# A change to a kernel

A Trainium2 kernel in Tile. Each change is traced through the code before it is run; then its result is given, and at the end why.

## The inputs

From the reference program:

~~~python
D_MODEL = 2048
BATCH = 1
SEQ = 512
DEPTH = 1
POOL_WINDOWS = (2, 4, 8, 16)
POOL_GROUPS = 4
POOL_GROUP_DIM = D_MODEL // 16
POOL_WIDTH = POOL_GROUPS * POOL_GROUP_DIM
GDN_HEAD_DIM = 128
GDN_HEADS = (3 * D_MODEL // 8) // GDN_HEAD_DIM
GDN_WIDTH = GDN_HEADS * GDN_HEAD_DIM
GDN_CONV = 4
GDN_CHUNK = 64
LRU_BLOCK_DIM = 128
LRU_WIDTH = D_MODEL - POOL_WIDTH - GDN_WIDTH
LRU_BLOCKS = LRU_WIDTH // LRU_BLOCK_DIM
LRU_CONV = 4
LRU_C = 8.0
IN_SIZES = (POOL_WIDTH, GDN_WIDTH, GDN_WIDTH, GDN_WIDTH, GDN_WIDTH, GDN_HEADS, GDN_HEADS, LRU_WIDTH, LRU_WIDTH)
IN_COLS = POOL_WIDTH + 4 * GDN_WIDTH + 2 * GDN_HEADS + 2 * LRU_WIDTH
D_FF = 3 * D_MODEL
FFN_CONV = 3
EPS = 1e-6
kernel_name = 'hymba_pool_gdn_rglru_convffn'
_drawn_inputs = setup_inputs
def setup_inputs(seed: int = 0) -> dict:
    key = jax.random.key(seed)
    ks = jax.random.split(key, 24)
    f32 = jnp.float32
    L = DEPTH
    nrm = lambda k, shape, sc: jax.random.normal(k, shape, f32) * sc
    gain = lambda k, shape: 1.0 + 0.02 * jax.random.normal(k, shape, f32)
    dt = jnp.exp(jax.random.uniform(ks[8], (L, GDN_HEADS), f32, np.log(1e-3), np.log(1e-1)))
    a0 = jax.random.uniform(ks[17], (L, LRU_WIDTH), f32, 0.9, 0.999) ** (1.0 / LRU_C)
    return {
        'x': nrm(ks[0], (BATCH, SEQ, D_MODEL), 1.0),
        'norm1_w': gain(ks[1], (L, D_MODEL)),
        'w_in': nrm(ks[2], (L, D_MODEL, IN_COLS), D_MODEL ** -0.5),
        'pool_w': nrm(ks[3], (L, POOL_GROUPS, POOL_GROUP_DIM, POOL_GROUP_DIM), POOL_GROUP_DIM ** -0.5),
        'pool_b': nrm(ks[4], (L, POOL_GROUPS, POOL_GROUP_DIM), 0.01),
        'pool_scale': 0.5 + 0.05 * jax.random.normal(ks[5], (L, POOL_WIDTH), f32),
        'gdn_conv_w': nrm(ks[6], (L, GDN_CONV, 3 * GDN_WIDTH), GDN_CONV ** -0.5),
        'gdn_a_log': jnp.log(jax.random.uniform(ks[7], (L, GDN_HEADS), f32, 1.0, 16.0)),
        'gdn_dt_bias': dt + jnp.log(-jnp.expm1(-dt)),
        'gdn_norm_w': gain(ks[9], (L, GDN_HEAD_DIM)),
        'lru_conv_w': nrm(ks[10], (L, LRU_CONV, LRU_WIDTH), LRU_CONV ** -0.5),
        'lru_conv_b': nrm(ks[11], (L, LRU_WIDTH), 0.01),
        'lru_wa': nrm(ks[12], (L, LRU_BLOCKS, LRU_BLOCK_DIM, LRU_BLOCK_DIM), LRU_BLOCK_DIM ** -0.5),
        'lru_ba': nrm(ks[13], (L, LRU_WIDTH), 0.01),
        'lru_wx': nrm(ks[14], (L, LRU_BLOCKS, LRU_BLOCK_DIM, LRU_BLOCK_DIM), LRU_BLOCK_DIM ** -0.5),
        'lru_bx': nrm(ks[15], (L, LRU_WIDTH), 0.01),
        'lru_lambda': jnp.log(a0 / (1.0 - a0)),
        'w_out': nrm(ks[16], (L, D_MODEL, D_MODEL), D_MODEL ** -0.5),
        'norm2_w': gain(ks[18], (L, D_MODEL)),
        'ffn_up': nrm(ks[19], (L, D_MODEL, 2 * D_FF), D_MODEL ** -0.5),
        'ffn_conv_w': nrm(ks[20], (L, FFN_CONV, D_FF), FFN_CONV ** -0.5),
        'ffn_down': nrm(ks[21], (L, D_FF, D_MODEL), D_FF ** -0.5),
        'final_norm_w': gain(ks[22], (D_MODEL,)),
    }
def setup_inputs(seed=0):
    import zlib
    import numpy as np
    out = dict(_drawn_inputs(seed))
    spreads = {}
    factors = {'norm1_w': 3.662,
     'pool_b': 64.0,
     'gdn_norm_w': 6.837,
     'lru_conv_b': 2.936,
     'lru_ba': 64.0,
     'lru_bx': 64.0,
     'norm2_w': 11.508,
     'final_norm_w': 7.944,
     'pool_scale': 6.437}
    for name, (base, spread) in spreads.items():
        noise = np.random.default_rng([zlib.crc32(name.encode()), seed]).standard_normal(out[name].shape)
        drawn = base * np.exp(spread * noise) if base else spread * noise
        out[name] = __import__('jax').numpy.asarray(drawn.astype(out[name].dtype))
    for name, factor in factors.items():
        out[name] = (out[name] * factor).astype(out[name].dtype)
    return out
~~~

## The kernel

This version passes the check below. Parts that the changes do not touch are left out, as marked.

~~~python
from contextlib import ExitStack
import numpy as np
import concourse.bass as bass
import concourse.tile as tile
from concourse import mybir
F32 = mybir.dt.float32
F32R = mybir.dt.float32r
BF16 = mybir.dt.bfloat16
I32 = mybir.dt.int32
AF = mybir.ActivationFunctionType
ALU = mybir.AluOpType
AX = mybir.AxisListType
PSUM = bass.MemoryType.PSUM
DRAM = bass.MemoryType.DRAM
P = 128
S = 512
D = 2048
KT = D // P
NC = S // P
H = 6
# ... lines 21 to 23 left out
NFF = 48
EPS = 1e-6
NT = 11
NW = 4
# ... lines 28 to 42 left out
UNITS = [(_k, _i, COL0[_k] + P * _i) for _k, _i in ORDER]
NU = len(UNITS)
KORDER = [0, 1, 2, 3] + [10 + i for i in range(6)] + [4 + i for i in range(6)]
HT, HK = S // 2, KT // 2
BLOCKS, SUMS = ["a11", "a12", "a22"], ["s3", "s1", "s2", "s4"]
DORD = [d + 8 * i for d in range(8) for i in range(2)]
G = 2
# ... lines 50 to 58 left out
class Body:
    def __init__(self, tc, io):
        self.tc, self.nc, self.io = tc, tc.nc, io
        self.now, self.cos, self.polling = 0.0, [], False
# ... lines 63 to 124 left out
        pt = self.aux.tile([P, S], F32, tag="aux", name=f"ps_{tag}")
# ... lines 126 to 133 left out
        ps = self.aux.tile([P, S], F32, tag="aux", name=f"{tag}_ps")
        for c in range(n):
            self.mm_s(ps[:, c * P:(c + 1) * P], rt[:, c:c + 1].broadcast_to([P, P]), self.ident)
        nc.scalar.copy(out=out, in_=ps[:, 0:n * P])
        self.rtok = rt
    def prep(self, src, name, pre="w"):
        nc = self.nc
        raw = self.wp.tile([P, 1024], F32, tag="raw", name=f"raw_{name}", bufs=3)
        nc.sync.dma_start(out=raw, in_=src)
        pool, n = (self.wp, NW) if pre == "w" else (self.wd, ND)
        hi = pool.tile([P, 1024], F32R, tag=pre + "hi", name=f"hi_{name}", bufs=n)
        lo = pool.tile([P, 1024], F32R, tag=pre + "lo", name=f"lo_{name}", bufs=n)
        nc.scalar.copy(out=hi, in_=raw)
        nc.vector.tensor_tensor(out=lo, in0=raw, in1=hi.bitcast(F32), op=ALU.subtract)
        return hi, lo
# ... lines 149 to 152 left out
    def mm3(self, ps, hi, lo, sl, a, b, start, stop):
        nc = self.nc
        nc.tensor.matmul(ps, hi[:, sl], a, start=start, stop=False)
        nc.tensor.matmul(ps, hi[:, sl], b, start=False, stop=False)
        nc.tensor.matmul(ps, lo[:, sl], a, start=False, stop=stop)
    def gemm(self, units, ah, al, before=None):
        for kt in range(KT):
# ... lines 160 to 162 left out
            for ps, wts in units:
                hi, lo = wts[kt // 8]
                self.mm3(ps, hi, lo, sl, ah[kt], al[kt], kt == 0, kt == KT - 1)
                self.step(3 * T_R)
    def prm(self, name, i=0):
        return self.prmt[:, COL[name] + i:COL[name] + i + 1]
    def square_into(self, ssum, x, pool, d, tag, bufs, eng):
# ... lines 170 to 173 left out
        sq = pool.tile([P, ssum.shape[1]], F32, tag=tag, name=f"sq{d}", bufs=bufs)
        nc.scalar.activation(sq, x, AF.Square)
        eng.tensor_tensor(out=ssum, in0=ssum, in1=sq, op=ALU.add)
    def split(self, x, n, name, scale=None):
        nc = self.nc
        h = self.ap_.tile([P, S], F32R, tag=f"ah{n}", name=f"{name}h{n}")
        l = self.ap_.tile([P, S], F32R, tag=f"al{n}", name=f"{name}l{n}")
        if scale is None:
            nc.scalar.copy(out=h, in_=x)
            nc.vector.tensor_tensor(out=l, in0=x, in1=h.bitcast(F32), op=ALU.subtract)
        else:
            nc.scalar.activation(h, x, AF.Copy, scale=scale)
            nc.vector.scalar_tensor_tensor(out=l, in0=x, scalar=scale, in1=h.bitcast(F32),
                                           op0=ALU.mult, op1=ALU.subtract)
        return h, l
    def run(self):
        tc, nc, io = self.tc, self.nc, self.io
        with ExitStack() as ctx:
            pool = lambda name, **k: ctx.enter_context(tc.tile_pool(name=name, **k))
            self.cp = cp = pool("const", bufs=1)
            self.sm = pool("small", bufs=1)
            self.wp = pool("wts", bufs=1)
            self.ap_ = pool("acts", bufs=1)
            self.mm = pool("mm", bufs=4, space=PSUM)
            self.aux = pool("aux", bufs=4, space=PSUM)
            self.dr = pool("scratch", bufs=1, space=DRAM)
            ctx.enter_context(tc.manual_schedule(engines=MANUAL))
            self.prmt = cp.tile([P, NPRM], F32, name="prmt")
            cst = cp.tile([P, 4, P], F32, name="cst")
            self.ident, self.upper, self.mask, self.ones = (cst[:, i, :] for i in range(4))
            self.cst = cst
            self.in_phase()
            self.out_phase()
    def psum(self, name):
        return self.mm.tile([P, S], F32, tag="mm", name=name)
    def auxt(self, name):
        return self.aux.tile([P, NC, P], F32, tag="aux", name=name)
    def tmp(self, name, shape=None, dt=F32):
        return self.tp.tile(shape or [P, S], dt, tag="t", name=name, bufs=NT)
    def parts(self, x, hi, lo):
        self.nc.scalar.copy(out=hi, in_=x)
        self.nc.vector.tensor_tensor(out=lo, in0=x, in1=hi.bitcast(F32), op=ALU.subtract)
    def in_phase(self):
        tc, nc, io = self.tc, self.nc, self.io
        with ExitStack() as ctx:
# ... lines 219 to 231 left out
            ssum = self.tmp("ssum1")
            psab = self.psum("psab")
            first = [self.psum("ps_f0"), self.psum("ps_f1")]
# ... lines 235 to 261 left out
            for kt in range(KT):
# ... lines 263 to 274 left out
                for u in range(2):
                    hi, lo = wts[u][kt // 8]
# ... lines 277 to 289 left out
            for n in range(2, NU):
                ps = self.psum(f"ps_u{n}")
                self.gemm([(ps, wts.pop(n))], ah, al)
                if n + 2 < NU:
                    wts[n + 2] = self.prep_unit(io["w_in"][n + 2], f"in{n + 2}")
                else:
                    out_w[n + 2 - NU] = [self.prep_half(io["w_out"][DORD[n + 2 - NU]], 0, f"o{n + 2 - NU}")]
# ... lines 297 to 303 left out
            for d in range(2):
                out_w[d].append(self.prep_half(io["w_out"][DORD[d]], 1, f"o{d}"))
            self.ah, self.al = [], []
            def take(kt):
                for n in range(len(self.ah), min(KT, kt + 3)):
# ... lines 309 to 312 left out
                    h, l = self.split(self.y[k], n, "y")
                    self.ah.append(h)
                    self.al.append(l)
# ... lines 316 to 318 left out
            self.out_w = [None, None] + [self.prep_unit(io["w_out"][DORD[d]], f"o{d}") for d in (2, 3)]
    def start(self, n, ps):
        kind, i, _ = UNITS[n]
# ... lines 322 to 339 left out
    def conv(self, x1, out, wname, i, K, bias=None):
        nc = self.nc
        w = lambda k: self.prm(wname, i * K + k)
        if bias is None:
            nc.scalar.activation(out, x1, AF.Copy, scale=w(K - 1))
        else:
            nc.scalar.activation(out, x1, AF.Identity, bias=bias, scale=w(K - 1))
        for d in range(1, K):
            nc.vector.scalar_tensor_tensor(out=out[:, d:], in0=x1[:, :S - d], scalar=w(K - 1 - d), in1=out[:, d:],
                                           op0=ALU.mult, op1=ALU.add)
    def gdn_gates(self, ssum, psab):
        nc, g1, io = self.nc, self.g1, self.io
        n = NC * H
        sel = g1.tile([P, 12], F32, name="sel")
        nc.sync.dma_start(out=sel, in_=io["sel"])
        hb = g1.tile([P, 2, H], F32, name="hb")
        nc.sync.dma_start(out=hb, in_=io["hb"].broadcast_to([P, 2, H]))
        abT = self.tmp("abT")
        nc.scalar.copy(out=abT, in_=psab)
        yield 1.5
        yield from self.token_rstd(ssum, g1, "n1", self.rstd)
        self.norm_ready = True
        pst = self.aux.tile([P, S], F32, tag="aux", name="ps_ab")
        for c in range(NC):
            nc.tensor.matmul(pst[:, c * 12:(c + 1) * 12], abT[:, c * P:(c + 1) * P], sel, start=True, stop=True)
            self.now += 0.43
# ... lines 366 to 368 left out
        t3 = lambda nm: g1.tile([P, NC, H], F32, name=nm)
        f2 = lambda t: t.rearrange("p c h -> p (c h)")
        beta, g, x, ea = t3("beta"), t3("g"), t3("gx"), g1.tile([P, 1, H], F32, name="ea")
        nc.vector.tensor_tensor(out=x, in0=ab[:, :, 0:H], in1=hb[:, 1:2, :].broadcast_to([P, NC, H]), op=ALU.add)
        nc.scalar.activation(beta, ab[:, :, H:2 * H], AF.Sigmoid)
        nc.scalar.activation(ea, hb[:, 0:1, :], AF.Exp)
        self.softplus(g1, f2(g), f2(x), n, "spg")
        nc.vector.scalar_tensor_tensor(out=g, in0=g, scalar=-1.0, in1=ea.broadcast_to([P, NC, H]),
                                       op0=ALU.mult, op1=ALU.mult)
        yield 17.0
        psg = self.aux.tile([P, S], F32, tag="aux", name="ps_g")
        nc.tensor.matmul(psg[:, 0:n], self.upper, f2(g), start=True, stop=True)
        nc.tensor.matmul(psg[:, n:2 * n], self.ones, f2(g), start=True, stop=True)
        self.now += 0.9
        G = g1.tile([P, 2, NC, H], F32, name="G")
        nc.vector.tensor_copy(G.rearrange("p a c h -> p (a c h)"), psg[:, 0:2 * n])
        eG = g1.tile([P, 2, NC, H], F32, name="eG")
        nc.scalar.activation(eG.rearrange("p a c h -> p (a c h)"), G.rearrange("p a c h -> p (a c h)"), AF.Exp)
        eD = t3("eD")
        nc.vector.tensor_tensor(out=eD, in0=G[:, 1], in1=G[:, 0], op=ALU.subtract)
# ... lines 389 to 391 left out
        self.gg, self.G, self.eGl, self.eG, self.neG, self.eD, self.beta = g, G[:, 0], eG[:, 1], eG[:, 0], neG, eD, beta
# ... lines 393 to 396 left out
    def gdn_front(self, kind, h, ps):
# ... lines 398 to 422 left out
        sq = self.tmp(f"sq_{kind}{h}", [P, NC, P])
        ss = gp.tile([P, NC], F32, tag=f"ss_{kind}", name=f"ss_{kind}{h}", bufs=2)
        for c in range(NC):
            nc.scalar.activation(sq[:, c, :], tok[:, c, :], AF.Square, accum_out=ss[:, c:c + 1])
        nc.vector.tensor_scalar(ss, ss, EPS, None, op0=ALU.add)
# ... lines 428 to 436 left out
            at = gp.tile([P, NC, P], F32, tag="at", name=f"at{h}", bufs=2)
# ... lines 438 to 453 left out
        for c in range(NC):
            nc.vector.scalar_tensor_tensor(out=ft[:, c, :], in0=pg[:, c, :], scalar=self.G[:, c, h:h + 1],
                                           in1=self.mask, op0=ALU.subtract, op1=ALU.min)
# ... lines 457 to 463 left out
        nc.scalar.copy(out=kbT, in_=pk)
# ... lines 465 to 474 left out
    def gdn_pair(self, p):
# ... lines 476 to 489 left out
        for j in range(31):
# ... lines 491 to 494 left out
            nc.gpsimd.tensor_tensor(out=tl[:, j + 1:32, 0:j + 1], in0=tl[:, j + 1:32, 0:j + 1], in1=t,
                                    op=ALU.subtract)
# ... lines 497 to 513 left out
    def tri_inverse(self, h, LT, T, TT):
        nc = self.nc
        for lev in (32, 64):
            px = self.auxt(f"ps_x{h}_{lev}")
            for c in range(NC):
                self.mm_s(px[:, c, :], LT[:, c, :], T[:, c, :])
            X = self.tmp(f"X{h}_{lev}", [P, NC, P])
            nc.scalar.copy(out=X, in_=px)
            yield 5.0
            py = self.auxt(f"ps_yt{h}_{lev}")
# ... lines 524 to 535 left out
    def gdn_scan(self, h):
# ... lines 537 to 539 left out
        TT, at, kbT, bv, kd, qT = hd["TT"], hd["at"], hd["kbT"], hd["bv"], hd["kd"], hd["q"]
        o = self.tmp(f"o{h}", [P, NC, P])
        mo = gp.tile([P, NC], F32, tag="mo", name=f"mo{h}", bufs=2)
        sq = self.tmp(f"sqo{h}", [P, NC, P])
        st = None
        small = lambda tag, nm: self.tp.tile([P, P], F32, tag=tag, name=nm, bufs=3 if tag == "st" else 2)
        for c in range(NC):
            if c == 0:
                r = bv[:, 0, :]
            else:
                a = self.auxt(f"ps_s{h}_{c}")
                self.mm_s(a[:, 0, :], kbT[:, c, :], st)
                self.mm_s(a[:, 1, :], qT[:, c * P:(c + 1) * P], st)
                r = small("r", f"r{h}_{c}")
                nc.vector.scalar_tensor_tensor(out=r, in0=a[:, 0, :], scalar=self.neG[:, c, h:h + 1], in1=bv[:, c, :],
                                               op0=ALU.mult, op1=ALU.add)
                o1 = small("o1", f"o1{h}_{c}")
                nc.scalar.activation(o1, a[:, 1, :], AF.Copy, scale=self.eG[:, c, h:h + 1])
                yield Y1
            b = self.auxt(f"ps_v{h}_{c}")
            self.mm_s(b[:, 0, :], TT[:, c, :], r)
            vn = small("vn", f"vn{h}_{c}")
            nc.scalar.copy(out=vn, in_=b[:, 0, :])
            yield Y2
            if c < NC - 1:
                d = self.auxt(f"ps_d{h}_{c}")
                self.mm_s(d[:, 0, :], kd[:, c, :], vn)
                st2 = small("st", f"st{h}_{c}")
                if c == 0:
                    nc.vector.tensor_copy(st2, d[:, 0, :])
                else:
                    nc.vector.scalar_tensor_tensor(out=st2, in0=st, scalar=self.eGl[:, c, h:h + 1], in1=d[:, 0, :],
                                                   op0=ALU.mult, op1=ALU.add)
                st = st2
            po = self.auxt(f"ps_o{h}_{c}")
# ... lines 575 to 577 left out
            else:
                nc.vector.tensor_tensor(out=o[:, c, :], in0=po[:, 0, :], in1=o1, op=ALU.add)
            nc.scalar.activation(sq[:, c, :], o[:, c, :], AF.Square, accum_out=mo[:, c:c + 1])
# ... lines 581 to 585 left out
        nc.vector.tensor_scalar(mo, mo, EPS, None, op0=ALU.add)
# ... lines 587 to 595 left out
        nc.scalar.activation(yt, pt.rearrange("p c d -> p (c d)"), AF.Copy, scale=self.prm("gnw"))
# ... lines 597 to 613 left out
    def lru_front(self, b, ps):
        nc, io = self.nc, self.io
        wl = self.tmp(f"wl{b}", [P, 2, P])
        nc.sync.dma_start(out=wl, in_=io["w_lru"][:, :, b, :])
        x1 = self.evac(ps, f"xr{b}")
        xc = self.tmp(f"xc{b}")
        self.conv(x1, xc, "lcw", b, 4, bias=self.prm("lcb", b))
        w2 = self.tmp(f"w2_{b}", [P, 2, 2 * P], F32R)
        self.parts(wl.rearrange("p a c -> p (a c)"), w2[:, 0, :], w2[:, 1, :])
        xh, xl = self.tmp(f"xch{b}", dt=F32R), self.tmp(f"xcl{b}", dt=F32R)
        self.parts(xc, xh, xl)
        yield 12.0
        gates = []
        for gi, bn in enumerate(("lba", "lbx")):
            pg = self.aux.tile([P, S], F32, tag="aux", name=f"ps_l{b}_{gi}")
            self.mm3(pg, w2[:, 0, :], w2[:, 1, :], slice(gi * P, gi * P + P), xh, xl, True, True)
            self.now += 3 * T_R
            t = self.tmp(f"lg{b}_{gi}")
            nc.scalar.activation(t, pg, AF.Sigmoid, bias=self.prm(bn, b))
            gates.append(t)
# ... lines 634 to 636 left out
        nc.scalar.activation(a, r, AF.Exp, scale=self.sc[:, b:b + 1])
        nc.scalar.activation(r, r, AF.Tanh, scale=self.nsc[:, b:b + 1])
        a2 = self.tmp(f"la2{b}")
        nc.gpsimd.tensor_tensor(out=a2, in0=a, in1=a, op=ALU.mult)
        nc.vector.scalar_tensor_tensor(out=a2, in0=a2, scalar=1.0, in1=r, op0=ALU.add, op1=ALU.mult)
# ... lines 642 to 645 left out
        nc.vector.tensor_tensor_scan(out=hh, data0=a, data1=i, initial=0.0, op0=ALU.mult, op1=ALU.add)
# ... lines 647 to 657 left out
    def pool_mixer(self, g, ps):
        nc = self.nc
        win = WINS[g]
        wp = self.tmp(f"wp{g}", [P, P])
        nc.sync.dma_start(out=wp, in_=self.io["w_pool"][:, g, :])
        u = self.evac(ps, f"u{g}")
        s, k = u, 1
        while k < win:
            s2 = self.tmp(f"pl{g}_{k}")
            nc.scalar.copy(out=s2[:, :k], in_=s[:, :k])
            nc.vector.tensor_tensor(out=s2[:, k:], in0=s[:, k:], in1=s[:, :S - k], op=ALU.add)
            s, k = s2, 2 * k
        d = self.tmp(f"pd{g}")
        nc.vector.scalar_tensor_tensor(out=d, in0=s, scalar=1.0 / win, in1=u, op0=ALU.mult, op1=ALU.subtract)
        nc.vector.tensor_tensor(out=d[:, :win], in0=s[:, :win], in1=self.rcnt[:, g, :win], op=ALU.mult)
        nc.vector.tensor_tensor(out=d[:, :win], in0=d[:, :win], in1=u[:, :win], op=ALU.subtract)
        w2 = self.tmp(f"wp2_{g}", [P, 2, P], F32R)
        self.parts(wp, w2[:, 0, :], w2[:, 1, :])
        dh, dl = self.tmp(f"pdh{g}", dt=F32R), self.tmp(f"pdl{g}", dt=F32R)
        self.parts(d, dh, dl)
        yield 9.0
        pp = self.aux.tile([P, S], F32, tag="aux", name=f"ps_p{g}")
        self.mm3(pp, w2[:, 0, :], w2[:, 1, :], slice(0, P), dh, dl, True, True)
        self.now += 3 * T_R
        y = self.gp.tile([P, S], F32, tag=("kT", "ft")[g % 2], name=f"y_pool{g}", bufs=2)
        nc.vector.tensor_scalar(y, pp, self.prm("pb", g), self.prm("psc", g), op0=ALU.add, op1=ALU.mult)
        self.y[g] = y
    def out_phase(self):
        tc, nc, io = self.tc, self.nc, self.io
        with ExitStack() as ctx:
# ... lines 688 to 707 stand in the diff
            self.forms = {f: [None] * HK for f in BLOCKS + SUMS}
            free = [f"{t}{n}" for n in range(KT) for t in ("ah", "al")]
            tt = nc.vector.tensor_tensor
            st = {}
            def act_tile(name, shape):
                return self.ap_.tile(shape, F32R, tag=free.pop(0), name=name)
            def sums(p):
# ... lines 715 to 721 stand in the diff
                tt(out=t[:, 2, :], in0=t[:, 1, :], in1=a11, op=ALU.subtract)
                tt(out=t[:, 3, :], in0=t[:, 2, :], in1=a12, op=ALU.add)
                tt(out=t[:, 0, :], in0=a11, in1=a21, op=ALU.subtract)
            def split_sums(p):
                t = st.pop(p)
                if p < HK - 2:
                    fh, fl = (ep.tile([P, 4, HT], F32R, tag=f"ea{2 * p + i}", name=f"fs{i}_{p}") for i in range(2))
                    nc.scalar.copy(out=fh, in_=t)
                    tt(out=fl, in0=t, in1=fh.bitcast(F32), op=ALU.subtract)
                    for i, f in enumerate(SUMS):
                        self.forms[f][p] = fh[:, i, :], fl[:, i, :]
                    return
                for n in range(2):
                    fh, fl = (act_tile(f"fs{i}_{p}_{n}", [P, 2, HT]) for i in range(2))
                    nc.scalar.copy(out=fh, in_=t[:, 2 * n:2 * n + 2, :])
                    tt(out=fl, in0=t[:, 2 * n:2 * n + 2, :], in1=fh.bitcast(F32), op=ALU.subtract)
                    for i in range(2):
                        self.forms[SUMS[2 * n + i]][p] = fh[:, i, :], fl[:, i, :]
            def split_block(x, h, l, d):
                nc.scalar.activation(h, x, AF.Copy, scale=self.prm("n2", d))
                nc.vector.scalar_tensor_tensor(out=l, in0=x, scalar=self.prm("n2", d), in1=h.bitcast(F32),
# ... lines 743 to 764 stand in the diff
                out_done(d, ps)
                squares(d, nc.gpsimd)
                if d >= HK:
                    sums(d - HK)
                    if d - HK < HK - 2:
                        split_sums(d - HK)
            def norm2():
                yield 5.0
                yield from self.token_rstd(ssum, g2, "n2", rstd)
            for n in range(2):
                finished(n, self.first_out[n])
            wts = self.out_w
            wts += [[] for _ in range(KT - len(wts))]
            half = lambda n, i: wts[n].append(self.prep_half(io["w_out"][DORD[n]], i, f"o{n}"))
            for n in range(2, KT - 2):
                ps = self.psum(f"ps_o{n}")
                self.gemm([(ps, wts[n])], self.ah, self.al)
                if n + 2 < KT - 2:
                    half(n + 2, 0)
                    half(n + 2, 1)
                elif n + 2 == KT - 2:
                    half(KT - 2, 0)
                    half(KT - 1, 0)
                else:
                    half(KT - 2, 1)
                    half(KT - 1, 1)
                if n < KT - 3:
                    finished(n, ps)
            up = UpProjection(self, ep, rstd)
            ctx.enter_context(tc.manual_schedule(engines={mybir.EngineType.DVE, mybir.EngineType.Activation,
                                                          mybir.EngineType.Pool}))
            def during(kt):
                if kt == 0:
                    finished(KT - 3, ps)
                elif kt == 2:
                    split_sums(HK - 2)
                elif kt == 3:
                    up.load(up.LEAD)
                p = {4: 0, 5: 1, 7: 2, 8: 3, 10: 4, 11: 5, 13: 6}.get(kt)
                if p is not None:
                    first_block(p)
                    second_blocks(p)
                if kt in (9, 12):
                    up.split(1 if kt == 9 else 2)
            last = [self.psum(f"ps_o{n}") for n in (KT - 2, KT - 1)]
            self.gemm([(last[i], wts[KT - 2 + i]) for i in range(2)], self.ah, self.al, before=during)
            for i in range(2):
                out_done(DORD[KT - 2 + i], last[i])
            first_block(HK - 1)
            up.split(3)
            sums(HK - 1)
            split_sums(HK - 1)
            second_blocks(HK - 1)
            def last_squares():
                for i in range(2):
# ... lines 820 to 862 stand in the diff
            r3 = g2.tile([P, 2, HS], F32, tag="rstd", name="rstd3")
            pts, norm_row = {}, {}
            AFTER = 9
            def sums(t, parts, last=False):
                first = t not in pts
                if first:
                    pts[t] = self.mm.tile([P, S], F32, tag="mm", name=f"ps_n3_{t}")
                for i, q in enumerate(parts):
                    for c in range(HS // P):
                        nc.tensor.matmul(pts[t][:, c:c + 1], q[:, c * P:(c + 1) * P], self.ones[:, 0:1],
                                         start=first and i == 0 and c == 0, stop=last and i == len(parts) - 1,
                                         skip_group_check=True)
                        self.now += 0.21
            def finish(t, late):
                sl = slice(t * HS, (t + 1) * HS)
                for d in range(ND_, KT):
                    nc.scalar.activation(acc[d][:, sl], acc[d][:, sl], AF.Copy, scale=self.prm("nf", d))
                yield 4.0 if t == 0 else 0.5
                n = HS // P
                sums(t, late[-2:] + [s3[:, t, :]], last=True)
                pt = pts[t]
                ms = g2.tile([P, n], F32, tag=f"ms{n}", name=f"ms3_{t}", bufs=2)
                nc.vector.tensor_scalar(ms, pt[:, 0:n], 1.0 / D, EPS, op0=ALU.mult, op1=ALU.add)
# ... lines 886 to 888 left out
                ps = self.aux.tile([P, S], F32, tag="aux", name=f"n3_ps{t}")
                for c in range(n):
                    self.mm_s(ps[:, c * P:(c + 1) * P], rt[:, c:c + 1].broadcast_to([P, P]), self.ident)
                nc.scalar.copy(out=r3[:, t, :], in_=ps[:, 0:HS])
                norm_row[t] = ps
            def scale(t, e):
                sl = slice(t * HS, (t + 1) * HS)
                a = acc[e][:, sl]
                if e < ND_:
                    nc.vector.scalar_tensor_tensor(out=a, in0=a, scalar=self.prm("nf", e), in1=norm_row[t][:, 0:HS],
                                                   op0=ALU.mult, op1=ALU.mult)
                else:
                    nc.gpsimd.tensor_tensor(out=a, in0=a, in1=r3[:, t, :], op=ALU.mult)
                if e % 2:
                    nc.sync.dma_start(out=io["outT"][:, e - 1:e + 1, sl], in_=acc2[e // 2][:, :, sl])
            for t in range(2):
                sl = slice(t * HS, (t + 1) * HS)
                late, ps8, n8 = [], {}, 8 if t == 0 else 0
                def part(d, i):
                    hi, lo = wl[d // 8][i]
                    wsl = slice((d % 8) * P, (d % 8) * P + P)
                    self.mm3(ps8[d][:, :HS], hi, lo, wsl, gh[j0 + i][:, sl], gl[j0 + i][:, sl], i == 0, i == G - 1)
                    self.step(3 * T_R * HS / S)
                def parts(ds):
                    for d in ds:
                        pl, tag = (self.mm, "mm") if d % 2 else (self.aux, "aux")
                        ps8[d] = pl.tile([P, S], F32, tag=tag, name=f"ps_e{t}_{d}")
                        part(d, 0)
                    for d in ds:
                        for i in range(1, G):
                            part(d, i)
                        a = acc[d][:, sl]
                        nc.vector.tensor_tensor(out=a, in0=a, in1=ps8[d][:, :HS], op=ALU.add)
                        q = self.ap_.tile([P, HS], F32, tag=("ah", "al")[t] + str(d), name=f"sq3_{t}_{d}")
                        if d == 0:
                            nc.scalar.activation(s3[:, t, :], a, AF.Square)
                            continue
                        nc.scalar.activation(q, a, AF.Square)
                        if d < KT - NP[t]:
                            nc.gpsimd.tensor_tensor(out=s3[:, t, :], in0=s3[:, t, :], in1=q, op=ALU.add)
                        else:
                            late.append(q)
                            if len(late) > 2:
                                sums(t, late[-3:-2])
                        if t == 1 and d > AFTER:
                            self.ensure(lambda: 0 in norm_row)
                            scale(0, d - AFTER - 1)
                            if d - AFTER - 1 + ND_ < KT:
                                scale(0, d - AFTER - 1 + ND_)
                if n8:
                    parts(range(n8))
                for d in range(n8, KT):
                    parts([d])
                if t == 1:
                    for e in range(KT - AFTER - 1, ND_):
                        scale(0, e)
                self.spawn(finish(t, late))
            self.ensure(lambda: not self.cos)
            for e in (0, 1, 10, 2, 3, 11, 4, 5, 12, 6, 7, 13, 8, 9, 14, 15):
                scale(1, e)
class UpProjection:
    SLOT = {"b11": 0, "t1": 3, "b22": 4, "b21": 5, "t2": 6, "t3": 8, "t4": 9}
    ACT_FORM = {"b22": "s4", "b11": "a11", "t3": "s3", "t1": "s1", "t2": "s2", "b21": "a12", "t4": "a22"}
    CHAIN = {"b11": ("ra", (0, 0)), "t1": ("ra", (1, 0)), "t2": ("ra", (1, 1)), "t4": ("ra", (0, 1)),
             "b22": ("rb", (1, 1)), "t3": ("rb", (1, 0)), "b21": ("rc", (0, 1))}
    NEXT = {"b11": "t1", "t1": "t2", "t2": "t4", "b22": "t3"}
    TAG = {"ra": ("raw", 3), "rb": ("r1", 2), "rc": ("r3", 1)}
    BANK = {"b22": "z", "t1": "z", "b11": "x", "b21": "x", "t2": "y", "t3": "y", "t4": "y"}
    LAG, LEAD = 3, 7
    def __init__(self, body, ep, rstd):
        self.b, self.nc, self.ep, self.rstd = body, body.nc, ep, rstd
        self.slots = sorted(((1 if (j, f) == (1, "b11") else 7 * j + o, j, f)
                             for j in range(NFF) for f, o in self.SLOT.items()))
        self.raw, self.parts, self.bank, self.st = {}, {}, {}, {}
        self.todo, self.gd = {}, {}
        self.n_load = self.n_split = 0
    def block(self, j, f):
        g, i = self.CHAIN[f][1]
        return self.b.io["w_up"][j, g][:, 8 * i:8 * i + 8, :].rearrange("p k c -> p (k c)")
    def load(self, n):
        while self.n_load < min(n, len(self.slots)):
            _, j, f = self.slots[self.n_load]
            self.n_load += 1
            if f in ("b22", "b11", "b21"):
                r = self.CHAIN[f][0]
                tag, bufs = self.TAG[r]
                pool = self.b.wp if tag == "raw" else self.ep
                t = pool.tile([P, 1024], F32, tag=tag, name=f"{r}{j}", bufs=bufs)
                self.nc.sync.dma_start(out=t, in_=self.block(j, f))
                self.raw[j, r] = t
    def split(self, n):
        nc, wp = self.nc, self.b.wp
        while self.n_split < min(n, len(self.slots)):
            _, j, f = self.slots[self.n_split]
            self.n_split += 1
            raw = self.raw[j, self.CHAIN[f][0]]
            hi = wp.tile([P, 1024], F32R, tag="whi", name=f"hi_{f}_{j}", bufs=NW)
            lo = wp.tile([P, 1024], F32R, tag="wlo", name=f"lo_{f}_{j}", bufs=NW)
            nc.scalar.copy(out=hi, in_=raw)
            nc.vector.tensor_tensor(out=lo, in0=raw, in1=hi.bitcast(F32), op=ALU.subtract)
            self.parts[j, f] = hi, lo
            if f in self.NEXT:
                nc.gpsimd.dma_start(out=raw, in_=self.block(j, self.NEXT[f]), accum_op=ALU.add)
    def product(self, j, f):
        nc, b = self.nc, self.b
        k = self.BANK[f]
        first = (j, k) not in self.bank
        if first:
            pool, tag = (b.aux, "aux") if k == "z" else (b.mm, "mm")
            self.bank[j, k] = pool.tile([P, S], F32, tag=tag, name=f"ps_{k}{j}")
        ps = self.bank[j, k][:, 0:HT]
        hi, lo = self.parts.pop((j, f))
        for kt in range(HK):
            sl = slice(kt * P, kt * P + P)
            ta, tb = b.forms[self.ACT_FORM[f]][kt]
            st, en = first and kt == 0, kt == HK - 1
            mm = lambda w, x, s, e: nc.tensor.matmul(ps, w[:, sl], x, start=s, stop=e, skip_group_check=True)
            mm(hi, ta, st, False)
            mm(hi, tb, False, False)
            mm(lo, ta, False, en)
        b.step(8 * 0.36)
    def stage(self, j, f):
        nc, ep, b = self.nc, self.ep, self.b
        x, y, z = (self.bank.get((j, k)) for k in "xyz")
        ps = lambda t: t[:, 0:HT]
# ... lines 1014 to 1020 stand in the diff
        s = self.st[j]
# ... lines 1022 to 1028 stand in the diff
            tt(out=s["gv"][:, 1, 0:HT], in0=ps(z), in1=s["v"], op=ALU.subtract)
        elif f == "t3":
            gv = s["gv"]
            tt(out=s["u3"], in0=s["p1"], in1=ps(y), op=ALU.add)
            tt(out=gv[:, 1, HT:S], in0=s["z1"], in1=s["u3"], op=ALU.subtract)
            at(1, lambda: tt(out=gv[:, 1, :], in0=gv[:, 1, :], in1=self.rstd, op=ALU.mult))
# ... lines 1035 to 1041 stand in the diff
            def gelu():
                nc.scalar.activation(h[:, 1, :], h[:, 1, :], AF.Gelu_apprx_tanh)
            def mul():
                tt(out=gv[:, 1, :], in0=gv[:, 1, :], in1=h[:, 1, :], op=ALU.mult)
                self.gd[j] = b.dr.tile([P, S], F32, name=f"g{j}")
            at(1, conv)
            at(2, gelu)
# ... lines 1049 to 1066 stand in the diff
    ch = lambda v: v.reshape(-1, P).T
    r = {}
    x = a["x"][0]
    r["x"] = c(x)
    r["xT"] = c(x.reshape(S, KT, P).transpose(2, 1, 0))
    w = a["w_in"][0].reshape(KT, P, -1)
    r["w_in"] = c(np.stack([w[:, :, c0:c0 + P].transpose(1, 0, 2) for _, _, c0 in UNITS]))
    r["w_ab"] = c(w[:, :, A0:A0 + 12].transpose(1, 0, 2))
    wo = a["w_out"][0].reshape(KT, P, KT, P)[np.array(KORDER)]
    r["w_out"] = c(wo.transpose(2, 1, 0, 3))
    r["w_up"] = c(a["ffn_up"][0].reshape(KT, P, 2, NFF, P).transpose(3, 2, 1, 0, 4))
    r["w_down"] = c(a["ffn_down"][0].reshape(NFF, P, D))
    r["w_lru"] = c(np.stack([a["lru_wa"][0], a["lru_wx"][0]]).transpose(2, 0, 1, 3))
    r["w_pool"] = c(a["pool_w"][0].transpose(1, 0, 2))
    taps = lambda v: v.reshape(v.shape[0], -1, P).transpose(2, 1, 0).reshape(P, -1)
    cols = {"gcw": taps(a["gdn_conv_w"][0]), "lcw": taps(a["lru_conv_w"][0]), "lcb": ch(a["lru_conv_b"][0]),
            "lba": ch(a["lru_ba"][0]), "lbx": ch(a["lru_bx"][0]), "lam": ch(a["lru_lambda"][0]),
            "pb": ch(a["pool_b"][0]), "psc": ch(a["pool_scale"][0]), "gnw": ch(a["gdn_norm_w"][0]),
            "fcw": taps(a["ffn_conv_w"][0]), "n2": ch(a["norm2_w"][0]),
            "nf": ch(a["final_norm_w"])}
    r["n1"] = c(ch(a["norm1_w"][0]))
    r["prm"] = c(np.concatenate([cols[n] for n, _ in _W], axis=1))
    r["hb"] = c(np.stack([a["gdn_a_log"][0], a["gdn_dt_bias"][0]])[None])
    i = np.arange(P)
    up = i[None, :] >= i[:, None]
    r["cst"] = c(np.stack([np.eye(P), up, np.where(up, 0.0, -1e30), np.ones((P, P))]).astype(np.float32)
# ... lines 1093 to 1099 left out
def kernel(**inputs):
# ... lines 1101 to 1103 left out
    arrays, io = {}, {}
    for name, v in _layout(inputs).items():
        arrays[f"in_{name}"] = v
        io[name] = nc.dram_tensor(f"in_{name}", v.shape, mybir.dt.from_np(v.dtype), kind="ExternalInput").ap()
    io["outT"] = nc.dram_tensor("outT", (P, KT, S), F32, kind="ExternalOutput").ap()
    with tile.TileContext(nc, schedule_with_timeline_sim=True) as tc:
        Body(tc, io).run()
# ... lines 1111 to 1113 left out
~~~

## The check

Each version is built for the chip and then run in the instruction-level simulator with its race detector on. The run must end, and the outputs must be finite and agree with the reference within bounds. A version can fail by a data race, a semaphore race, a deadlock, NaN or inf, wrong values, a read of memory that it has not written, or a refusal by the build. The simulator fills memory that was never written with NaN and refuses most reads of bytes that still belong to an earlier tile. Tile gives a tile its slot at its first write; tiles of one tag take their slots in the order in which the code first writes them, while other ready work may be reordered; a deadlock over slots is found when the kernel is built.

## Change 1, to the kernel above

~~~diff
--- before.py
+++ after.py
@@ -688,20 +688,12 @@
             pool = lambda name, **k: ctx.enter_context(tc.tile_pool(name=name, **k))
             g2 = pool("g2", bufs=1)
             ep = self.ep = pool("ffn", bufs=1)
-            def acc_tiles(src, nm):
-                acc, acc2 = [], []
-                for d in range(0, KT, 2):
-                    t = ep.tile([P, 2, S], F32, tag=f"acc{d}", name=f"{nm}{d}")
-                    nc.sync.dma_start(out=t, in_=src(d))
-                    acc2.append(t)
-                    acc += [t[:, 0, :], t[:, 1, :]]
-                return acc, acc2
             xp = []
             for p in range(HK):
                 t = ep.tile([P, 2, S], F32, tag=f"acc{2 * p}", name=f"xp{p}")
                 nc.sync.dma_start(out=t, in_=io["xT"].rearrange("q (i k) s -> q k i s", i=2)[:, p])
                 xp.append(t)
-            acc = lambda d: xp[d % HK][:, d // HK, :]
+            res = lambda d: xp[d % HK][:, d // HK, :]
             x1d = self.dr.tile([P, KT, S], F32, name="x1d")
             ssum = g2.tile([P, S], F32, tag="ssum", name="ssum2")
             rstd = g2.tile([P, S], F32, tag="rstd", name="rstd2")
@@ -715,7 +707,7 @@
                 big = p == HK - 1
                 xs = ep.tile([P, 2, S], F32, tag="acc12" if big else "r3", name=f"xs{p}")
                 for i in range(2):
-                    nc.scalar.activation(xs[:, i, :], acc(p + 8 * i), AF.Copy, scale=self.prm("n2", p + 8 * i))
+                    nc.scalar.activation(xs[:, i, :], res(p + 8 * i), AF.Copy, scale=self.prm("n2", p + 8 * i))
                 t = st[p] = ep.tile([P, 4, HT], F32, tag="acc8" if big else "r1", name=f"st{p}", bufs=1 if big else 2)
                 a11, a21, a12, a22 = xs[:, 0, 0:HT], xs[:, 0, HT:S], xs[:, 1, 0:HT], xs[:, 1, HT:S]
                 tt(out=t[:, 1, :], in0=a21, in1=a22, op=ALU.subtract)
@@ -743,22 +735,22 @@
                                                op0=ALU.mult, op1=ALU.subtract)
             def first_block(p):
                 t = act_tile(f"fa_{p}", [P, 2, HT])
-                split_block(acc(p)[:, 0:HT], t[:, 0, :], t[:, 1, :], p)
+                split_block(res(p)[:, 0:HT], t[:, 0, :], t[:, 1, :], p)
                 self.forms["a11"][p] = t[:, 0, :], t[:, 1, :]
             def second_blocks(p):
                 h, l = (act_tile(f"fb{i}_{p}", [P, S]) for i in range(2))
-                split_block(acc(p + 8), h, l, p + 8)
+                split_block(res(p + 8), h, l, p + 8)
                 self.forms["a12"][p] = h[:, 0:HT], l[:, 0:HT]
                 self.forms["a22"][p] = h[:, HT:S], l[:, HT:S]
             def out_done(d, ps):
-                tt(out=acc(d), in0=acc(d), in1=ps, op=ALU.add)
-                nc.gpsimd.dma_start(out=x1d[:, d, :], in_=acc(d))
+                tt(out=res(d), in0=res(d), in1=ps, op=ALU.add)
+                nc.gpsimd.dma_start(out=x1d[:, d, :], in_=res(d))
             def squares(d, eng, tag="r1", bufs=2):
                 if d == 0:
-                    nc.scalar.activation(ssum, acc(d), AF.Square)
+                    nc.scalar.activation(ssum, res(d), AF.Square)
                     return
                 sq = ep.tile([P, S], F32, tag=tag, name=f"sq{d}", bufs=bufs)
-                nc.scalar.activation(sq, acc(d), AF.Square)
+                nc.scalar.activation(sq, res(d), AF.Square)
                 eng.tensor_tensor(out=ssum, in0=ssum, in1=sq, op=ALU.add)
             def finished(n, ps):
                 d = DORD[n]
@@ -820,43 +812,74 @@
                     squares(DORD[KT - 2 + i], nc.vector, ("acc10", "acc6")[i], 1)
                 self.spawn(norm2())
             up.todo[1] = [last_squares]
-            gd = up.run()
+            NS = len(up.slots)
+            acc, acc2 = [None] * KT, [None] * (KT // 2)
+            gh, gl, wd, graw = {}, {}, {}, {}
+            chunks = [(0, 1), (0, 0)] + [(j0, i) for j0 in range(G, NFF, G) for i in range(2)]
+            first = [12, 13, 14, 15, 8, 9, 10, 11, 6, 7, 0, 1, 2, 3, 4, 5]
+            def acc_load(d):
+                t = acc2[d // 2] = ep.tile([P, 2, S], F32, tag=f"acc{d}", name=f"accd{d}")
+                nc.sync.dma_start(out=t, in_=x1d[:, d:d + 2, :])
+                acc[d:d + 2] = t[:, 0, :], t[:, 1, :]
+            def g_load(j0):
+                graw[j0] = ep.tile([P, G, S], F32, tag="r3", name=f"graw{j0}")
+                for i in range(G):
+                    nc.sync.dma_start(out=graw[j0][:, i, :], in_=up.gd[j0 + i])
+            def g_split(j):
+                j0, i = j // G * G, j % G
+                odd = j0 // G % 2
+                t = ep.tile([P, 2, S], F32R, tag=("r1", f"ea{i}")[odd], name=f"gs{j}", bufs=(2, 1)[odd])
+                self.parts(graw[j0][:, i, :], t[:, 0, :], t[:, 1, :])
+                gh[j], gl[j] = t[:, 0, :], t[:, 1, :]
+            raws = {}
+            def w_load(c):
+                j0, i = chunks[c]
+                for k in range(G):
+                    t = raws[c, k] = self.wp.tile([P, 1024], F32, tag="raw", name=f"raw_d{c}_{k}", bufs=3)
+                    nc.sync.dma_start(out=t, in_=io["w_down"][j0 + k][:, 1024 * i:1024 * i + 1024])
+            def w_split(c, k):
+                hi, lo = (self.wp.tile([P, 1024], F32R, tag=t, name=f"{t}_d{c}_{k}", bufs=NW) for t in ("whi", "wlo"))
+                self.parts(raws.pop((c, k)), hi, lo)
+                wd.setdefault(c, []).append((hi, lo))
+            for k, fn in ((25, lambda: acc_load(12)), (24, lambda: acc_load(14)), (9, lambda: w_load(0)),
+                          (6, lambda: g_load(0)), (5, lambda: acc_load(6)), (3, lambda: w_split(0, 0)),
+                          (3, lambda: acc_load(8)), (2, lambda: g_split(0)), (2, lambda: w_split(0, 1)),
+                          (1, lambda: g_split(1)), (1, lambda: w_load(1)), (0, lambda: acc_load(10))):
+                up.todo.setdefault(NS - k, []).append(fn)
+            for e, d in ((1, 0), (3, 2), (4, 4)):
+                up.todo.setdefault(NS + e, []).append(lambda d=d: acc_load(d))
+            for i in range(NS):
+                up.slot(i)
             self.ensure(lambda: not self.cos)
-            gh, gl = {}, {}
-            def load_g(j):
-                q = j // G % 2
-                raw = ep.tile([P, S], F32, tag=f"ea{2 + j % 2}", name=f"graw{j}")
-                nc.sync.dma_start(out=raw, in_=gd[j])
-                t = ep.tile([P, 2, S], F32R, tag=("r1", f"ea{j % 2}")[q], name=f"gs{j}", bufs=(2, 1)[q])
-                nc.scalar.copy(out=t[:, 0, :], in_=raw)
-                nc.vector.tensor_tensor(out=t[:, 1, :], in0=raw, in1=t[:, 0, :].bitcast(F32), op=ALU.subtract)
-                gh[j], gl[j] = t[:, 0, :], t[:, 1, :]
-            def down_weights(j0, i):
-                return [self.prep(io["w_down"][j][:, 1024 * i:1024 * i + 1024], f"d{j}_{i}")
-                        for j in range(j0, j0 + G)]
-            for j in range(G):
-                load_g(j)
-            wd = down_weights(0, 0)
-            acc, acc2 = acc_tiles(lambda d: x1d[:, d:d + 2, :], "accd")
-            for j0 in range(0, NFF - G, G):
-                for d in range(KT):
-                    if d == 0:
-                        nxt = down_weights(j0, 1)
-                        for j in range(j0 + G, j0 + 2 * G):
-                            load_g(j)
-                    if d == 8:
-                        wd = nxt
-                        nxt = down_weights(j0 + G, 0)
-                    ps = self.aux.tile([P, S], F32, tag="aux", name=f"ps_d{j0}_{d}")
+            n = 0
+            for c, (j0, half) in enumerate(chunks[:-2]):
+                ds = first[8 * (c % 2):8 * (c % 2) + 8] if c < 2 else range(8 * half, 8 * half + 8)
+                for i, d in enumerate(ds):
+                    if n % 2 == 0 and c < 2:
+                        up.slot(NS + n // 2)
+                    n += 1
+                    if i == 0 and c > 0:
+                        w_load(c + 1)
+                    if i == 1 and c % 2 == 0:
+                        g_load(j0 + G)
+                    if i in (4, 5):
+                        w_split(c + 1, i - 4)
+                    if i in (6, 7) and c % 2 == 0:
+                        g_split(j0 + G + i - 6)
+                    pl, tag = (self.mm, "mm") if d % 2 else (self.aux, "aux")
+                    ps = pl.tile([P, S], F32, tag=tag, name=f"ps_d{j0}_{d}")
                     wsl = slice((d % 8) * P, (d % 8) * P + P)
-                    for i in range(G):
-                        hi, lo = wd[i]
-                        self.mm3(ps, hi, lo, wsl, gh[j0 + i], gl[j0 + i], i == 0, i == G - 1)
+                    for k in range(G):
+                        hi, lo = wd[c][k]
+                        self.mm3(ps, hi, lo, wsl, gh[j0 + k], gl[j0 + k], k == 0, k == G - 1)
                     self.step(3 * G * T_R)
                     nc.vector.tensor_tensor(out=acc[d], in0=acc[d], in1=ps, op=ALU.add)
-                wd = nxt
+            c = len(chunks) - 1
+            w_load(c)
+            for k in range(G):
+                w_split(c, k)
             j0 = NFF - G
-            wl = [wd, down_weights(j0, 1)]
+            wl = [wd[c - 1], wd[c]]
             HS = S // 2
             NP, ND_ = (2, 6), 10
             s3 = g2.tile([P, 2, HS], F32, tag="ssum", name="ssum3")
@@ -1014,7 +1037,7 @@
         tt = nc.vector.tensor_tensor
         at = lambda d, fn: self.todo.setdefault(self.now + d, []).append(fn)
         if f == "b11":
-            e = ep.tile([P, 4, HT], F32, tag=f"acc{2 * (j % 2)}", name=f"e{j}")
+            e = ep.tile([P, 4, HT], F32, tag=f"acc{6 * (1 - j % 2)}", name=f"e{j}")
             self.st[j] = {"p1": e[:, 0, :], "z1": e[:, 1, :], "v": e[:, 2, :], "u3": e[:, 3, :]}
             nc.scalar.copy(out=e[:, 0, :], in_=ps(x))
             return
@@ -1022,7 +1045,7 @@
         if f == "t1":
             nc.scalar.copy(out=s["z1"], in_=ps(z))
         elif f == "b21":
-            s["gv"] = ep.tile([P, 2, S], F32, tag=f"acc{4 + 2 * (j % 2)}", name=f"gv{j}")
+            s["gv"] = ep.tile([P, 2, S], F32, tag=f"acc{4 + 6 * (1 - j % 2)}", name=f"gv{j}")
             nc.scalar.copy(out=s["gv"][:, 0, 0:HT], in_=ps(x))
         elif f == "t2":
             tt(out=s["v"], in0=s["p1"], in1=ps(y), op=ALU.add)
@@ -1035,7 +1058,7 @@
         elif f == "t4":
             gv = s["gv"]
             tt(out=gv[:, 0, HT:S], in0=s["p1"], in1=ps(y), op=ALU.add)
-            h = ep.tile([P, 2, S], F32, tag=f"acc{8 + 2 * (j % 2)}", name=f"h{j}")
+            h = ep.tile([P, 2, S], F32, tag=f"acc{2 + 6 * (1 - j % 2)}", name=f"h{j}")
             def conv():
                 tt(out=h[:, 0, :], in0=gv[:, 0, :], in1=self.rstd, op=ALU.mult)
                 b.conv(h[:, 0, :], h[:, 1, :], "fcw", j, 3)
@@ -1049,18 +1072,16 @@
             at(3, mul)
             at(4, lambda: nc.sync.dma_start(out=self.gd[j], in_=gv[:, 1, :]))
             del self.st[j]
-    def run(self):
-        n = len(self.slots)
-        for self.now in range(n + 5):
-            self.load(self.now + self.LEAD + 1)
-            self.split(self.now + self.LAG + 1)
-            for fn in self.todo.pop(self.now, []):
-                fn()
-            if self.now < n:
-                _, j, f = self.slots[self.now]
-                self.product(j, f)
-                self.stage(j, f)
-        return self.gd
+    def slot(self, now):
+        self.now = now
+        self.load(now + self.LEAD + 1)
+        self.split(now + self.LAG + 1)
+        for fn in self.todo.pop(now, []):
+            fn()
+        if now < len(self.slots):
+            _, j, f = self.slots[now]
+            self.product(j, f)
+            self.stage(j, f)
 def _layout(inputs):
     c = np.ascontiguousarray
     a = {k: np.asarray(v) for k, v in inputs.items()}
~~~

### Trace

1. The hunks in diff order.
   - Hunk 1: `acc_tiles` goes, and `acc` over the `xp` tiles is renamed `res`.
   - Hunks 2 and 3: readers of those tiles are renamed in `sums`, `first_block`, `second_blocks`, `out_done` and `squares`.
   - Hunk 4: `up.run()` is replaced by scheduled closures, `up.slot(i)` calls, and a chunked down projection. Tags touched are acc0 to acc14, r1, r3, ea0 to ea3, raw, whi, wlo, mm and aux.
   - Hunk 5: tile `e{j}` moves from `acc{2 * (j % 2)}` to `acc{6 * (1 - j % 2)}`.
   - Hunk 6: `gv{j}` moves from acc4/acc6 to `acc{4 + 6 * (1 - j % 2)}`.
   - Hunk 7: `h{j}` moves from acc8/acc10 to `acc{2 + 6 * (1 - j % 2)}`.
   - Hunk 8: `run` becomes `slot(now)`.

2. Rename. Every printed use before the loads of `x1d` becomes `res`. The list `acc` is now bound after them, and the closures `scale` and `finish` read it only later. `acc2[e // 2]` is filled by `acc_load` at `d // 2`. The rename leaves no printed name unbound.

3. Slot numbering. Positions are 7j+o, with (1,b11) moved to position 1. Sorted, index 0 is (0,b11), 1 is (1,b11), 2 is (0,t1), 3 b22, 4 b21, 5 t2, 6 t3, 7 t4. From there the index is position minus 2. For j=46: b11 320, t3 328, t4 329. For j=47: b11 327, t1 330, b22 331, b21 332, t2 333, t3 334, t4 335. NS = 7·48 = 336, which agrees.

4. New tags in numbers.
   - Even j: e in acc6, gv in acc10, h in acc8.
   - Odd j: e in acc0, gv in acc4, h in acc2.

   The old tags were e0 acc0, e1 acc2, gv0 acc4, gv1 acc6, h0 acc8, h1 acc10. All have one buffer and hold 4 KiB per partition, so space does not grow here.

5. Do the early tenants of these tags finish in time? The `xp` tiles occupy acc0 to acc14. The last block of `sums` puts `xs7` in acc12 and `st7` in acc8, both traced before slot 0. `h0` in acc8 comes after t4 at index 7, so that is closed. `xp3` in acc6 holds res(3) and res(11). Its readers are traced before slot 0, so `e0` can take acc6.

6. The other early tenant is `last_squares`, with `up.todo[1] = [last_squares]`. It calls `squares(DORD[KT - 2 + i], nc.vector, ("acc10", "acc6")[i], 1)`. `DORD[14]` is 7 and `DORD[15]` is 15, so `sq7` goes to acc10 and `sq15` to acc6.

   By hand, `slot(0)` does load, split, no todo, product(0,b11), stage. The stage creates `e0` in acc6 and runs `nc.scalar.copy(out=e[:, 0, :], in_=ps(x))`, its first write. `slot(1)` then pops todo[1]. `sq7` takes acc10 once `xp5` is free. `sq15` must take acc6 for `nc.scalar.activation(sq, res(d), AF.Square)`, but acc6 belongs to `e0`.

7. When is `e0` released? Its later accesses include:
   - index 2: `nc.scalar.copy(out=s["z1"], in_=ps(z))`
   - index 5: the DVE write of `s["v"]`
   - index 6: the write of `s["u3"]`
   - index 7: a read of `s["p1"]`

   All are traced after `sq15`. The slot becomes free only when all accessors have run.

8. Could the scheduler move `sq15` behind them? The code enters `tc.manual_schedule(engines={mybir.EngineType.DVE, mybir.EngineType.Activation, mybir.EngineType.Pool})` before `up` runs, so ScalarE keeps code order. `sq15` and the `z1` copy are both on ScalarE, with `sq15` first. `sq15` waits for the release of `e0`, the release waits for the `z1` copy, and that copy stands behind `sq15`. The Trainium skill's PSUM page states that the ScalarE queue is strict FIFO, so the chip offers no way round either. One buffer (`bufs=1`) leaves no second slot. This is a closed cycle.

9. Does the old version have the same cycle? Its `e0` was in acc0 and `e1` in acc2. acc6 was first reused by `gv1` at (1,b21), index 10, and acc10 by `h1` after index 14. Both come after slot 1, so `sq15` preceded its successor. The cycle comes from hunk 5 alone. On acc10, `gv0` is created at index 4, after `sq7`, and does not collide.

10. Tail of the up projection.
    - `acc_load(6)` at 331 follows the last `e46` access at 329.
    - `acc_load(8)` at 333 follows `mul` on `h46` at 332.
    - `acc_load(10)` at 336 follows the gv46 store at 333.
    - acc0 at 337 follows 335; acc2 at 339 follows `mul` at 338; acc4 at 340 follows the store at 339, which runs first in its slot.
    - acc12 at 311 and acc14 at 312 have had no new tenant since the out projection.

    These orders hold.

11. Down inputs. `g_load(0)` at 330 takes r3 after the split of b21 of j=47, traced at 329. `g_split(0)` at 334 takes r1 after the last t3 split at 331. `w_load(0)` at 327 takes two of the three raw slots, and the third holds ra47, whose last split is at 332. `w_load(1)` at 335 follows both `w_split(0, ...)` calls, at 333 and 334.

    The gs2 and gs3 tiles in ea0 and ea1 come after index 335, the last reader of the forms. The extra slots run for n = 0, 2, ..., 14, reaching NS+7, so the store at 339 is emitted. acc6 and acc7 are used from n=8, and d=0 from n=10, after its load at n=2.

12. Down loop. `chunks` has 48 entries, and `chunks[:-2]` ends at (44,1), c=45. c=44 loads and splits g46 and g47. c=45 loads and splits chunk 46. Chunk 47 is handled after the loop, and `wl = [wd[46], wd[47]]` has halves 0 and 1 of j0=46. The first two chunks cover halves 1 and 0 for j0=0, so each d is visited once. No index fault appears.

13. Weighing. The tail and the down projection are ordered by their tags and data dependences. At the front, `e0` holds the only acc6 slot while `sq15`, earlier on ScalarE than the rest of `e0`'s accesses, asks for it. That is certain on every schedule with ScalarE in code order. It should be met while the kernel is built, before any value is computed. The forecast is a slot deadlock.

Verdict before the run: it deadlocks (chance of passing: 4 in 100).

### Result

The version deadlocked.

~~~text
DeadlockException: Deadlock detected!
Tile sq15_6465 (needed by I-6466, InstActivation from kernel.py::753) is waiting for a slot of tag 'acc6' of pool 'ffn' (bufs=1); all of that tag's slots are held by e0_6456.
Tile rb2_6746 (needed by I-6747, InstDMACopy from kernel.py::1000) is waiting for a slot of tag 'r1' of pool 'ffn' (bufs=2); all of that tag's slots are held by rb0_6253, rb1_6495.
If the tiles on a line above must be live at the same time, raise bufs= for their tag or give some of them another tag.
  line 1130, in kernel: with tile.TileContext(nc, schedule_with_timeline_sim=True) as tc:
~~~

## Trying a fix

Steps 6 to 8 found this: the message's `sq15`, refused `acc6` by `e0`, is their cycle. `rb2`, waiting on `r1` behind `rb0` and `rb1`, follows from the stalled ScalarE. `sq15` needs a tag idle at slot 1: `acc2` is, until `h1`, and the new tail order stays.

~~~diff
--- before.py
+++ after.py
@@ -810,5 +810,5 @@
             def last_squares():
                 for i in range(2):
-                    squares(DORD[KT - 2 + i], nc.vector, ("acc10", "acc6")[i], 1)
+                    squares(DORD[KT - 2 + i], nc.vector, ("acc10", "acc2")[i], 1)
                 self.spawn(norm2())
             up.todo[1] = [last_squares]
~~~

The last readers of `xp1` in `acc2` are traced before slot 0, and `h1` first writes that tag after index 14, behind `sq15` and its DVE add. `sq7` keeps `acc10`, ahead of `gv0` at index 4. The 2 KiB tile fits the 4 KiB tag, so space does not grow. The remaining risk is a second fault in the tail or the chunked down projection, whose slots and counts recount cleanly. Chance of passing: 88 in 100.

The patched version passed the check.

The run confirms that the build finds an order and that the values agree; the patched version was not run on a chip. The patch cures the fault for the check and adds no wait. It gives up no part of the change and no intended overlap. That the `r1` line went away with the cycle supports the try's reading of it as a consequence. The tail hunks passed only together, so no single one is proven.

## Why change 1 failed

The rule that decides the case has two halves: a single-buffer tag passes on only after every access of its tenant, and `manual_schedule` keeps Activation in code order. The first comes from the tag's one buffer, the second from the kernel's own call.

Before the change, the even `e{j}` used acc0, so between `xp3` and `gv1` at index 10 acc6 had no tenant but `sq15` itself, from slot 1.

On a chip. The build stops while the instructions are being ordered, so no program exists and nothing reaches a chip.

The trace in hindsight. Steps 6 to 8 decided it, and the result bears them out.

Two side remarks are false. Step 3 says that the index is position minus 2 from there on. No (48,b11) fills position 336, so for t3 and t4 of j=47 it is position minus 3; the 334 and 335 that the step gives are right. Step 10 says of the store at 339 that it "runs first in its slot". `acc_load(2)` was put in `todo[NS + 3]`, that is 339, before any slot ran, so it comes first and the store is appended later. The order the step needs, the store at 339 before `acc_load(4)` at 340, still holds.

The slot indices, the 48 chunks and the load and split slots recount correctly. The trace did not foresee the r1 line of the message. The patched version supports the closures in steps 10 to 12 in the simulator only.

To carry over. When a change renumbers single-buffer tags of a pipelined stage, list every deferred callback that still names an old tag, and check whether its first write falls between the first and last accesses of the tag's new tenant on an engine kept in code order.
